# A change to a kernel

A Trainium2 kernel in raw Bass. Each change is traced through the code before it is run; then its result is given, and at the end why.

## The inputs

From the reference program:

~~~python
D_MODEL = 2048
BATCH = 1
SEQ = 256
DEPTH = 2
HEAD_DIM = 128
DN_HEADS = 6
DN_CONV = 4
DN_CHUNK = 64
POOL_WINDOWS = (2, 4, 8, 16)
POOL_GROUPS = 4
POOL_GROUP_DIM = 128
SWA_HEADS = 6
SWA_KV_HEADS = 2
SWA_WINDOW = 128
SWA_BLOCK = 128
ROPE_THETA = 10000.0
D_FF = 5632
FFN_CONV = 3
NORM_EPS = 1e-6
DN_W = DN_HEADS * HEAD_DIM
POOL_W = POOL_GROUPS * POOL_GROUP_DIM
SWA_W = SWA_HEADS * HEAD_DIM
SWA_KV_W = SWA_KV_HEADS * HEAD_DIM
MIX_W = DN_W + POOL_W + SWA_W
IN_SIZES = (3 * DN_W, DN_W, DN_HEADS, DN_HEADS, POOL_W, SWA_W, SWA_KV_W, SWA_KV_W)
IN_W = int(sum(IN_SIZES))
IN_OFFSETS = tuple(int(v) for v in np.cumsum(IN_SIZES)[:-1])
kernel_name = "hybrid_parallel_heads_deltanet_pool_swa"
_drawn_inputs = setup_inputs
def setup_inputs(seed: int = 0) -> dict:
    key = jax.random.key(seed)
    ks = jax.random.split(key, 24)
    f32 = jnp.float32
    def nrm(k, shape, scale):
        return jax.random.normal(k, shape, f32) * scale
    def gain(k, shape):
        return 1.0 + 0.02 * jax.random.normal(k, shape, f32)
    x = jax.random.normal(ks[0], (BATCH, SEQ, D_MODEL), f32)
    offs = jax.random.randint(ks[1], (BATCH, 1), 0, 1024)
    positions = (offs + jnp.arange(SEQ)[None, :]).astype(jnp.int32)
    dt = jnp.exp(jax.random.uniform(ks[2], (DEPTH, DN_HEADS), f32, math.log(1e-3), math.log(1e-1)))
    return {
        "x": x,
        "positions": positions,
        "norm_mix_pre": gain(ks[3], (DEPTH, D_MODEL)),
        "w_in": nrm(ks[4], (DEPTH, D_MODEL, IN_W), D_MODEL ** -0.5),
        "dn_conv_w": nrm(ks[5], (DEPTH, DN_CONV, 3 * DN_W), DN_CONV ** -0.5),
        "dn_a_log": jnp.log(jax.random.uniform(ks[6], (DEPTH, DN_HEADS), f32, 1.0, 16.0)),
        "dn_dt_bias": dt + jnp.log(-jnp.expm1(-dt)),
        "dn_norm_w": gain(ks[7], (DEPTH, HEAD_DIM)),
        "pool_w": nrm(ks[8], (DEPTH, POOL_GROUPS, POOL_GROUP_DIM, POOL_GROUP_DIM), POOL_GROUP_DIM ** -0.5),
        "pool_scale": gain(ks[9], (DEPTH, POOL_W)),
        "swa_sinks": nrm(ks[10], (DEPTH, SWA_HEADS), 1.0),
        "w_out": nrm(ks[11], (DEPTH, MIX_W, D_MODEL), MIX_W ** -0.5),
        "norm_mix_post": gain(ks[12], (DEPTH, D_MODEL)),
        "norm_ffn_pre": gain(ks[13], (DEPTH, D_MODEL)),
        "ffn_w_up": nrm(ks[14], (DEPTH, D_MODEL, 2 * D_FF), D_MODEL ** -0.5),
        "ffn_conv_w": nrm(ks[15], (DEPTH, FFN_CONV, 2 * D_FF), FFN_CONV ** -0.5),
        "ffn_conv_b": nrm(ks[16], (DEPTH, 2 * D_FF), 0.01),
        "ffn_w_down": nrm(ks[17], (DEPTH, D_FF, D_MODEL), D_FF ** -0.5),
        "norm_ffn_post": gain(ks[18], (DEPTH, D_MODEL)),
    }
def setup_inputs(seed=0):
    import zlib
    import numpy as np
    out = dict(_drawn_inputs(seed))
    spreads = {}
    factors = {'dn_norm_w': 3.948, 'pool_scale': 3.342, 'ffn_conv_b': 4.825, 'norm_ffn_post': 3.385}
    for name, (base, spread) in spreads.items():
        noise = np.random.default_rng([zlib.crc32(name.encode()), seed]).standard_normal(out[name].shape)
        drawn = base * np.exp(spread * noise) if base else spread * noise
        out[name] = jnp.asarray(drawn.astype(out[name].dtype))
    for name, factor in factors.items():
        out[name] = (out[name] * factor).astype(out[name].dtype)
    return out
~~~

## The kernel

This version passes the check below. Parts that the changes do not touch are left out, as marked.

~~~python
from contextlib import ExitStack
import concourse.bass as bass
import numpy as np
from concourse import mybir
F32 = mybir.dt.float32
F32R = mybir.dt.float32r
I32 = mybir.dt.int32
ALU = mybir.AluOpType
ACT = mybir.ActivationFunctionType
AX = mybir.AxisListType
P = 128
D = 2048
T = 256
TT = T // P
KT = D // P
DEPTH = 2
HD = 128
DN_H = 6
DN_TILES = 3 * DN_H
DN_TAPS = 4
# ... lines 21 to 23 left out
NPOOL = 4
SWA_H, SWA_KV = 6, 2
REP = SWA_H // SWA_KV
FF = 5632
FT = FF // P
FFN_TAPS = 3
# ... lines 30 to 33 left out
COL_BA = COL_Z + DN_H * HD
COL_POOL = COL_BA + 2 * DN_H
COL_SQ = COL_POOL + NPOOL * P
# ... lines 37 to 42 stand in the diff
SUBS = 4 * PAIRS
# ... lines 44 to 49 left out
R_PRE, R_FFN, R_DNC, R_PS = 0, KT, 2 * KT, 2 * KT + DN_TAPS * DN_TILES
R_DNW = R_PS + NPOOL
R_ONE = R_DNW + 1
R_FC = R_ONE
R_FB = R_FC + FFN_TAPS * 2 * FT
R_ALL = R_FB + 2 * FT
FROWS = R_ALL - R_ONE
C_ID, C_U, C_LS, C_BD = 0, P, 2 * P, 3 * P
# ... lines 58 to 61 left out
C_ALL = C_SGN + 1
# ... lines 63 to 80 left out
def trunk(nc, a, out):
    with ExitStack() as ctx:
        def sb(name, shape, dt=F32):
            return ctx.enter_context(nc.sbuf_tensor(name, shape, dt))
        used = {}
        def sem(name):
            if name not in used:
# ... lines 88 to 111 stand in the diff
        gtmp = sb("gtmp", [P, 4, DN_H, TT])
        ba = sb("ba", [P, TT, NBA])
        vec = sb("vec", [P, 11, 4])
        soft = sb("soft", [P, 4, REP, 2])
        mhalf = sb("mhalf", [P, 16])
        ps = ctx.enter_context(nc.psum_tensor("ps", [P, 8, 512], F32))
        ident = const[:, C_ID:C_ID + P]
        upper = const[:, C_U:C_U + P]
        lower = const[:, C_LS:C_LS + P]
        block = const[:, C_BD:C_BD + P]
# ... lines 122 to 128 stand in the diff
        pw, pw_t, inv, attn, u_m, w_t, o_m = q_s, k_s, v_s, qn, qd, kn, e1
        v_new, state = vs[:, 0:256], vs[:, 256:512]
        rope_x, roped = scr[:, 0:2, :].rearrange("p a (b n) -> p (a b) n", n=T), scr[:, 2:4, :].rearrange("p a (b n) -> p (a b) n", n=T)
# ... lines 132 to 145 left out
        raw_b = raw[:, :, :].rearrange("p s (k n) -> p s k n", n=D)
# ... lines 147 to 153 stand in the diff
        blk = ctx.enter_context(nc.Block())
# ... lines 155 to 157 left out
        A_PAIRS = N_IN + N_UP
        def sub_count(l, q, j=0):
            return l * SUBS + 8 * j + (4 * q + 8)
        def gates_act(act, l):
            act.wait_ge(sem("gate_x"), l + 1)
            act.activation(gtmp[:, 1], gtmp[:, 0], ACT.Abs).then_inc(sem("gate_abs"), 1)
# ... lines 164 to 170 stand in the diff
            act.wait_ge(sem("gate_sums"), l + 1)
            act.activation(gate[:, 3], gate[:, 1], ACT.Exp)
            act.activation(gate[:, 4], gtmp[:, 3], ACT.Exp)
            act.activation(gate[:, 5:7].rearrange("p v h t -> p (v h t)"), ps[:, 7, 24:48],
                           ACT.Exp).then_inc(sem("gate_exp"), 1)
        def swa_act(act, l, kv, more, init):
            v = l * SWA_KV + kv + 1
            act.wait_ge(sem("v_turned"), v)
            act.activation(v_tok, ps[:, 2, 0:T], ACT.Copy).then_inc(sem("v_tok_ready"), 1)
# ... lines 180 to 186 left out
            act.activation(soft[:, 2], soft[:, 2], ACT.Exp).then_inc(sem("exps_done"), 1)
# ... lines 188 to 195 left out
        def pool_act(act, l):
# ... lines 197 to 203 stand in the diff
            for dst, t0 in ((q_s, T_QKV), (k_s, T_QKV + DN_H), (v_s, T_QKV + 2 * DN_H)):
                act.activation(dst, act_t[:, bass.ds(2 * g + (2 * ahead + t0), 2), :].rearrange("p a n -> p (a n)"),
                               ACT.Silu).then_inc(sem("dn_silued"), 1)
        def delta_act(act, l, g, more, init, ahead):
# ... lines 208 to 212 left out
            hold(act, sem("evacuated"), l * A_PAIRS + 4 * g + (P_GROUP + 4 + 2))
# ... lines 214 to 217 left out
            for i, dst in enumerate((kn_t, qn_t, qd_t)):
                act.wait_ge(sem("normed_turned"), 3 * v - 2 + i)
                act.activation(dst, ps[:, 5 + i, :], ACT.Copy).then_inc(sem("normed_copied"), 1)
# ... lines 221 to 223 left out
            act.activation(e2, e2, ACT.Exp).then_inc(sem("decayed"), 1)
# ... lines 225 to 227 left out
            act.activation(pw_t, ps[:, 5, :], ACT.Copy).then_inc(sem("nt_copied"), 1)
            more(5)
            for k in range(5):
                act.wait_ge(sem("squared"), 5 * v - 4 + k)
                act.activation(pw, ps[:, 3, :], ACT.Copy).then_inc(sem("pw_copied"), 1)
# ... lines 233 to 237 left out
            act.activation(u_m, ps[:, 5, :], ACT.Copy).then_inc(sem("u_copied"), 1)
# ... lines 239 to 246 left out
            more(15)
# ... lines 248 to 254 stand in the diff
            dve.tensor_scalar(gtmp[:, 0], gtmp[:, 0], 0.0, None, ALU.max)
            dve.wait_ge(sem("gate_ln"), l + 1)
            dve.tensor_scalar(gtmp[:, 2], gtmp[:, 2], 1.0, None, ALU.add)
            dve.drain()
            dve.tensor_tensor(gtmp[:, 0], gtmp[:, 0], gtmp[:, 1], ALU.add)
# ... lines 260 to 266 stand in the diff
            dve.tensor_copy(gate[:, 1].rearrange("p h t -> p (h t)"), ps[:, 7, 0:12])
# ... lines 268 to 271 left out
        def rope_dve(dve, l, kv):
# ... lines 273 to 282 left out
            dve.tensor_tensor(roped, roped, rope_x, ALU.add).then_inc(sem("roped"), 1)
        def swa_dve(dve, l, kv, more, finish):
            v = l * SWA_KV + kv + 1
            dve.wait_ge(sem("scores_done"), v)
            dve.scalar_tensor_tensor(prob, ps[:, 3:6, 0:3 * P], QSCALE,
                                     const[:, C_SWA:C_SWA + 3 * P].unsqueeze(1).broadcast_to([P, REP, 3 * P]),
                                     ALU.mult, ALU.add)
            dve.drain()
# ... lines 291 to 297 stand in the diff
            dve.tensor_tensor(soft[:, 2], sinks, soft[:, 0], ALU.subtract)
# ... lines 299 to 321 left out
        def delta_dve(dve, l, g, more, finish, windowed=lambda: None):
# ... lines 323 to 419 left out
            more(14, 15)
# ... lines 421 to 427 stand in the diff
            gm = gate[:, 0].rearrange("p h t -> p (h t)")
            chunk0, chunk1 = (block[:, CH * c:CH * c + 1].broadcast_to([P, P]) for c in range(2))
# ... lines 430 to 432 left out
        def swa_pe(pe, l, kv, more):
            v = l * SWA_KV + kv + 1
            pe.wait_ge(sem("swa_out"), v)
            pe.wait_ge(sem("evacuated"), l * A_PAIRS + 5)
# ... lines 437 to 455 left out
            for i in range(REP):
                bank, c = 3 + i // 2, (i % 2) * T
                pt = prob_t[:, i, :]
                pe.matmul(ps[:, bank, c:c + P], v_tok[:, 0:P], pt[:, 0:P], start=i != 1, stop=True,
                          skip_group_check=True)
                pe.matmul(ps[:, bank, c + P:c + T], v_tok[:, 0:P], pt[:, P:2 * P], start=False, stop=False,
                          skip_group_check=True)
                ins = pe.matmul(ps[:, bank, c + P:c + T], v_tok[:, P:T], pt[:, 2 * P:3 * P], start=False,
                                stop=True, skip_group_check=True)
            ins.then_inc(sem("pv_done"), 1)
# ... lines 466 to 471 stand in the diff
            ins.then_inc(sem("pool_mixed"), 1)
        def delta_pe(pe, l, g, more, tail=lambda: None):
# ... lines 474 to 478 left out
            def turn(bank, src):
                for m in range(4):
                    ins = pe.transpose(ps[:, bank, m * P:(m + 1) * P], mats(src)[:, m, :], ident)
                return ins
            v = l * NG + g + 1
            for i, src in enumerate((q_s, k_s, v_s)):
                pe.wait_ge(sem("dn_silued"), 4 * v - 3 + i)
                turn(2 + i, src).then_inc(sem("qkv_turned"), 1)
            more(0, 1)
            pe.wait_ge(sem("delta_out"), v)
            for i, src in enumerate((kn, qn, qd)):
                pe.wait_ge(sem("normed"), 3 * v - 2 + i)
                turn(5 + i, src).then_inc(sem("normed_turned"), 1)
# ... lines 492 to 557 left out
            pe.wait_ge(sem("o_ready"), v)
# ... lines 559 to 568 stand in the diff
            def form_a(l, q, j, w, col):
                pair(l, q, j, raw_a[:, q % 2, :, :],
                     w[at(l), :, :, bass.ds(col, 256)].rearrange("l p k n -> (l p) k n"))
            def form_b(l, q, j, w, k):
                pair(l, q, j, raw_b[:, q % 2, :, :],
                     w[at(l), :, bass.ds(k, 2), :].rearrange("l p k n -> (l p) k n"))
# ... lines 575 to 601 stand in the diff
                with sp.Fori(0, NG) as g:
# ... lines 603 to 609 left out
                sp.wait_ge(sem("mixed"), l + 2)
# ... lines 611 to 614 left out
                sp.wait_ge(sem("x_new"), 16 * l + 16)
# ... lines 616 to 619 left out
            for t in range(TT):
                sp.wait_ge(sem("x_new"), 16 * DEPTH + 4 * (t + 1))
# ... lines 622 to 624 left out
        def _(pool):
            pool.memset(mhalf[:], -0.5).then_inc(sem("mhalf_set"), 1)
            pool.wait_ge(sem("mhalf_set"), 1)
            def root(dst, src, n, of, value, done):
                pool.wait_ge(sem(of), value)
                pool.tensor_tensor(dst, src, mhalf[:, 0:n], ALU.pow).then_inc(sem(done), 1)
# ... lines 631 to 634 left out
            def windows(l):
                hold(pool, sem("evacuated"), l * A_PAIRS + (N_IN + 2))
# ... lines 637 to 642 left out
                for i in range(1, NPOOL):
                    src, dst = win[i % 2], win[(i + 1) % 2]
# ... lines 645 to 648 left out
                for g in range(NPOOL):
# ... lines 650 to 656 stand in the diff
                         8, "qk_ms", l * NG + g + 1, "qk_rs")
# ... lines 658 to 666 left out
        def _(act):
# ... lines 668 to 670 left out
            def hi_part(l, q, j, s):
                if s == 0:
                    act.wait_ge(landed[q % 2], l * (PAIRS // 2 * 16) + 16 * j + 16 * (q // 2 + 1))
                act.wait_ge(sub_used, l * SUBS + 8 * j + ((s + 1) if q == 1 else (4 * q + s + 1)))
                act.activation(w_hi[:, s, :], raw[:, q % 2, s * 1024:(s + 1) * 1024], ACT.Copy).then_inc(hi_done, 1)
            def pre_norm(l, f, col, hi_next):
                if f == 1:
                    hi_next(0)
# ... lines 679 to 688 stand in the diff
                    act.wait_ge(sem("h_turned"), 16 * l + (8 * f + b + 1))
# ... lines 690 to 696 stand in the diff
            def post_norm(l, q_last):
                for n, bank in enumerate(BANK_ORDER):
                    if n % 4 == 0:
                        act.drain()
                        act.wait_ge(sub_used, sub_count(l, q_last) - (1 if n == 0 else 0))
                    act.activation(squares[:, n % 4, :], ps[:, bank, :], ACT.Square,
                                   accum_out=small[:, bank:bank + 1]).then_inc(sem("post_sq"), 1)
            def x_hi(l, q, j, k, subs=None):
                act.wait_ge(sub_used, l * SUBS + 8 * j + (4 * q if subs is None else subs + 4))
                act.activation(h_hi[:, 2 * (q % 2):2 * (q % 2) + 2, :], act_t[:, bass.ds(k, 2), :],
                               ACT.Copy).then_inc(sem("x_hi_done"), 1)
            def form_b(l, base, n):
                with act.Fori(0, n // 2 - 1) as j:
# ... lines 710 to 725 stand in the diff
                def more_of(q, j, part_at=ALL_PLACES):
# ... lines 727 to 730 left out
                def conv_init(q, j, tile):
                    act.wait_ge(sub_used, sub_count(l, q, j))
# ... lines 733 to 739 stand in the diff
                    def init(i):
                        if 2 * kv + i < 3:
# ... lines 742 to 762 left out
                def ffn_init(l, j, ab):
                    act.wait_ge(sub_used, sub_count(l, P_UP + ab, j))
                    if ab == 0:
# ... lines 766 to 773 stand in the diff
                    act.activation(y_ab[:, 0, :, :], y_ab[:, 0, :, :], ACT.Silu).then_inc(sem("silued"), 1)
# ... lines 775 to 793 left out
                act.wait_ge(sem("hidden"), l * (FT // 2) + (FT // 2 + 1))
# ... lines 795 to 797 left out
        def _(dve):
# ... lines 799 to 801 left out
            def lo_part(l, q, j, s):
                dve.wait_ge(hi_done, l * SUBS + 8 * j + (4 * q + s + 1))
                dve.tensor_tensor(w_lo[:, s, :], raw[:, q % 2, s * 1024:(s + 1) * 1024],
                                  w_hi[:, s, :].bitcast(F32), ALU.subtract).then_inc(lo_done, 1)
            def mean(kind, l, f, t, ssq, ms):
# ... lines 807 to 809 left out
                dve.tensor_scalar(small[:, ms + t:ms + t + 1], small[:, ssq + 16 + t:ssq + 17 + t], 1.0 / D, EPS,
                                  ALU.mult, ALU.add).then_inc(sem(kind + "_ms"), 1)
# ... lines 812 to 834 stand in the diff
                        lo_next(b // 2 + 1)
            def post_norm(l, f):
# ... lines 837 to 845 left out
                for t in range(TT):
                    dve.wait_ge(sem("post_rs"), 4 * l + (2 * f + t + 1))
                    for c in range(4):
                        xc = x[:, t, c * 512:(c + 1) * 512]
                        dve.scalar_tensor_tensor(xc, h_tok[:, t, c * 512:(c + 1) * 512], small[:, 44 + t:45 + t], xc,
# ... lines 851 to 858 stand in the diff
                dve.tensor_tensor(h_lo[:, sl, :], act_t[:, bass.ds(k, 2), :], h_hi[:, sl, :].bitcast(F32),
                                  ALU.subtract).then_inc(sem("x_lo_done"), 1)
            def form_b(l, base, n, f):
                with dve.Fori(0, n // 2 - 1) as j:
# ... lines 863 to 868 stand in the diff
                dve.drain().then_inc(sem(name), n)
            dve.wait_ge(sem("const_in"), 16)
            dve.wait_ge(sem("pos_in"), 16)
# ... lines 872 to 885 left out
            dve.tensor_scalar(sin_t[:], sin_t[:], const[:, C_SGN:C_SGN + 1], None, ALU.mult)
# ... lines 887 to 905 stand in the diff
                                    ps[:, q % 2, :]).then_inc(sem("evacuated"), 1)
                for i, (_, tile) in enumerate(HEAD):
# ... lines 908 to 913 stand in the diff
                        decays_dve(dve, l)
# ... lines 915 to 919 left out
                def conv_taps(q, j, inits, tile):
                    dve.wait_ge(sem("conv_init"), l * 9 + inits)
                    for k in range(1, DN_TAPS):
                        if k > 1:
                            dve.drain()
                        for i in range(2):
# ... lines 926 to 932 stand in the diff
                    def finish(i):
                        if 2 * kv + i < 3:
# ... lines 935 to 939 left out
                with dve.Fori(0, NG - 1) as g:
                    def finish(i):
# ... lines 942 to 944 left out
                        else:
                            dve.wait_ge(sub_used, sub_count(l, q, 2 * g))
                            dve.tensor_scalar(
                                act_t[:, bass.ds(2 * g + (T_Z + 2), 2), :].rearrange("p a n -> p (a n)"),
                                ps[:, q % 2, :], 1.0, None, ALU.mult).then_inc(sem("evacuated"), 1)
# ... lines 950 to 970 left out
                def taps(l, j, ab):
                    dve.wait_ge(sem("ffn_init"), l * N_UP + 2 * j + (ab + 1))
                    for k in range(1, FFN_TAPS):
                        if k > 1:
                            dve.drain()
                        for i in range(2):
# ... lines 977 to 983 stand in the diff
                    taps(l, j, 0)
# ... lines 985 to 994 left out
                    dve.wait_ge(sem("silued"), l * (FT // 2) + j + 1)
# ... lines 996 to 1007 left out
        def _(pe):
            def three(dst, w, wl, xs, xl, start):
                pe.matmul(dst, w, xs, start=start, stop=False, skip_group_check=True)
                pe.matmul(dst, w, xl, start=False, stop=False, skip_group_check=True)
                return pe.matmul(dst, wl, xs, start=False, stop=True, skip_group_check=True)
# ... lines 1013 to 1015 left out
            def part_a(l, q, j, n, s, after_norm=None):
                if after_norm is not None:
                    hold(pe, sem("h_lo_done"), 16 * l + (8 * after_norm + 2 * s + 2))
                if s == 0:
                    pe.wait_ge(sem("evacuated"), l * A_PAIRS + 2 * j + (n + 1))
                pe.wait_ge(lo_done, l * SUBS + 8 * j + (4 * q + s + 9))
# ... lines 1022 to 1026 left out
                ins.then_inc(sub_used, 1)
            def gate_pair(l):
                pe.wait_ge(sem("evacuated"), l * A_PAIRS + 1)
                pe.wait_ge(lo_done, l * SUBS + 12)
# ... lines 1031 to 1041 stand in the diff
                    if first and f == 0 and s == 1:
                        hold(pe, sem("pool_out"), l + 1)
                        hold(pe, sem("delta_out"), l * NG + NG + 1)
                    if first and f == 1 and s == 1:
                        hold(pe, sem("evacuated"), l * A_PAIRS + (N_IN + N_UP + 2))
                    pe.wait_ge(lo_done, l * SUBS + 8 * j + (4 * q + s + 9))
                    k = 2 * (q % 2) + s // 2
                    for t in range(TT):
                        tok = slice(t * P, (t + 1) * P)
                        for c in range(2):
                            dst = ps[:, bank_of(t, 2 * (s % 2) + c), :]
                            w, wl = (v[:, s, 512 * c:512 * (c + 1)] for v in (w_hi, w_lo))
                            ins = three(dst, h_hi[:, k, tok], h_lo[:, k, tok], w, wl, first and s < 2)
                    ins.then_inc(sub_used, 1)
            def form_b(l, base, n, f):
                for i in range(2):
                    pair_b(l, base + i, 0, i, f, i == 0)
                with pe.Fori(0, n // 2 - 1) as j:
# ... lines 1060 to 1093 stand in the diff
                    def more(*places):
# ... lines 1095 to 1106 left out
                with pe.Fori(0, N_UP // 2 - 1) as j:
# ... lines 1108 to 1114 stand in the diff
        "pool_scale", "swa_sinks", "w_out", "norm_mix_post", "norm_ffn_pre", "ffn_w_up", "ffn_conv_w",
        "ffn_conv_b", "ffn_w_down", "norm_ffn_post"]
# ... lines 1117 to 1123 stand in the diff
        arrays["in_" + name] = v
        aps[name] = nc.dram_tensor("in_" + name, v.shape, mybir.dt.from_np(v.dtype), kind="ExternalInput").ap()
    arrays["in_consts"] = constants()
    aps["consts"] = nc.dram_tensor("in_consts", (P, C_ALL), F32, kind="ExternalInput").ap()
# ... lines 1128 to 1131 left out
~~~

## The check

Each version is built for the chip and then run in the instruction-level simulator with its race detector on. The run must end, and the outputs must be finite and agree with the reference within bounds. A version can fail by a data race, a semaphore race, a deadlock, NaN or inf, wrong values, a read of memory that it has not written, or a refusal by the build. The simulator fills memory that was never written with NaN and refuses most reads of bytes that still belong to an earlier tile.

## Change 1, to the kernel above

~~~diff
--- before.py
+++ after.py
@@ -37,6 +37,7 @@
 COL_SK = COL_SQ + SWA_H * HD
 COL_SV = COL_SK + SWA_KV * HD
 NBA = 2 * DN_H
+GW_ALL = KT * NBA + P - NBA
 N_IN, N_OUT, N_UP, N_DOWN = 20, KT // 2, 2 * FT // 2, FT // 2
 P_IN, P_OUT, P_UP, P_DOWN = 0, N_IN, N_IN + N_OUT, N_IN + N_OUT + N_UP
 PAIRS = P_DOWN + N_DOWN
@@ -88,24 +89,26 @@
                 used[name] = ctx.enter_context(nc.semaphore(name))
             return used[name]
         x = sb("x", [P, TT, D])
-        h_hi = sb("h_hi", [P, KT, T], F32R)
-        h_lo = sb("h_lo", [P, KT, T], F32R)
+        h_both = sb("h_both", [P, KT, 2, T], F32R)
+        h_hi, h_lo = h_both[:, :, 0, :], h_both[:, :, 1, :]
         raw = sb("raw", [P, 2, 4096])
         w_hi = sb("w_hi", [P, 4, 1024], F32R)
         w_lo = sb("w_lo", [P, 4, 1024], F32R)
-        gw = sb("gw", [P, KT * NBA])
-        gw_hi = sb("gw_hi", [P, KT * NBA], F32R)
-        gw_lo = sb("gw_lo", [P, KT * NBA], F32R)
+        gw = sb("gw", [P, GW_ALL])
+        gw_hi = sb("gw_hi", [P, GW_ALL], F32R)
+        gw_lo = sb("gw_lo", [P, GW_ALL], F32R)
+        gate_half = sb("gate_half", [P, T])
+        gate_rows = sb("gate_rows", [P, T])
         act_t = sb("act_t", [P, FT, T])
         scr = sb("scratch", [P, 18, 512])
         const = sb("const", [P, C_ALL])
         cos_t = sb("cos_t", [P, T])
         sin_t = sb("sin_t", [P, T])
-        rows1 = sb("rows1", [P, P])
-        rows2 = sb("rows2", [P, 3, P])
-        par = sb("par", [P, R_ALL])
+        rows1 = sb("rows1", [P, DEPTH, P])
+        rows2 = sb("rows2", [P, DEPTH, 3, P])
+        par_all = sb("par", [P, DEPTH, R_ALL])
         pool_w = sb("pool_w", [P, NPOOL, P])
-        heads = sb("heads", [P, 3, DN_H])
+        heads_all = sb("heads", [P, DEPTH, 3, DN_H])
         small = sb("small", [P, 64])
         gate = sb("gate", [P, 7, DN_H, TT])
         gate_g = sb("gate_g", [P, 7, 4])
@@ -122,7 +125,6 @@
         h_tok = scr[:, 0:8, :].rearrange("p a (b n) -> p (a b n)", b=1).rearrange("p (t d) -> p t d", t=TT)
         w_post = scr[:, 8:12, :]
         squares = scr[:, 12:16, :]
-        roots = scr[:, 17, 0:TT * P].rearrange("p (t n) -> p t n", t=TT)
         y_ab = scr[:, 16:18, :].rearrange("p a (b n) -> p a b n", b=2)
         (q_s, k_s, v_s, z_s, qn, qd, kn, kbeg, kdec, vb, kn_t, qn_t, qd_t, e1, e2, vs, gb) = (
             scr[:, i, :] for i in range(17))
@@ -147,7 +149,7 @@
         landed = [sem("landed0"), sem("landed1")]
         hi_done, lo_done, sub_used = sem("hi_done"), sem("lo_done"), sem("sub_used")
         def at(l):
-            return bass.ds(l, 1)
+            return slice(l, l + 1)
         def hold(eng, s, value):
             eng.wait_ge(s, value)
             eng.sem_inc(sem("passed"), 1)
@@ -164,7 +166,7 @@
             act.drain()
             act.activation(gtmp[:, 1], gtmp[:, 1], ACT.Exp, scale=-1.0)
             act.activation(gtmp[:, 2], ba[:, :, 0:DN_H].rearrange("p t h -> p h t"), ACT.Exp, scale=-1.0)
-            act.activation(heads[:, 0, :], heads[:, 0, :], ACT.Exp)
+            act.activation(heads_all[:, l, 0, :], heads_all[:, l, 0, :], ACT.Exp)
             act.drain()
             act.activation(gtmp[:, 1], gtmp[:, 1], ACT.Ln, bias=1.0).then_inc(sem("gate_ln"), 1)
         def decays_act(act, l):
@@ -197,7 +199,7 @@
             act.wait_ge(sem("pool_mixed"), l + 1)
             for g in range(NPOOL):
                 ins = act.activation(act_t[:, T_POOL + g, :], ps[:, g // 2, (g % 2) * T:(g % 2 + 1) * T],
-                                     ACT.Copy, scale=par[:, R_PS + g:R_PS + g + 1])
+                                     ACT.Copy, scale=par_all[:, l, R_PS + g:R_PS + g + 1])
             ins.then_inc(sem("pool_out"), 1)
         def silu_qkv(act, l, g, ahead=0):
             hold(act, sem("evacuated"), l * A_PAIRS + 4 * g + (4 * ahead + P_GROUP + 3 + 2))
@@ -248,7 +250,7 @@
         def gate_x_dve(dve, l):
             dve.drain()
             dve.tensor_tensor(gtmp[:, 0], ba[:, :, DN_H:NBA].rearrange("p t h -> p h t"),
-                              heads[:, 1, :].unsqueeze(2).broadcast_to([P, DN_H, TT]), ALU.add)
+                              heads_all[:, l, 1, :].unsqueeze(2).broadcast_to([P, DN_H, TT]), ALU.add)
             dve.drain().then_inc(sem("gate_x"), 1)
         def gates_dve(dve, l):
             dve.wait_ge(sem("gate_abs"), l + 1)
@@ -260,7 +262,7 @@
             dve.reciprocal(gate[:, 2], gtmp[:, 2])
             dve.drain()
             dve.scalar_tensor_tensor(gate[:, 0], gtmp[:, 0], -1.0,
-                                     heads[:, 0, :].unsqueeze(2).broadcast_to([P, DN_H, TT]), ALU.mult, ALU.mult)
+                                     heads_all[:, l, 0, :].unsqueeze(2).broadcast_to([P, DN_H, TT]), ALU.mult, ALU.mult)
             dve.drain().then_inc(sem("gate_g_ready"), 1)
         def decays_dve(dve, l):
             dve.wait_ge(sem("gate_summed"), l + 1)
@@ -291,7 +293,7 @@
             dve.tensor_reduce(soft[:, 0, :, 0], prob[:, :, 0:P], AX.X, ALU.max)
             dve.tensor_reduce(soft[:, 0, :, 1], prob[:, :, P:3 * P], AX.X, ALU.max)
             dve.drain()
-            sinks = heads[:, 2, 3 * kv:3 * kv + 3].unsqueeze(2).broadcast_to([P, REP, 2])
+            sinks = heads_all[:, l, 2, 3 * kv:3 * kv + 3].unsqueeze(2).broadcast_to([P, REP, 2])
             dve.tensor_tensor(soft[:, 0], soft[:, 0], sinks, ALU.max)
             dve.drain()
             dve.tensor_scalar(soft[:, 1], soft[:, 0], -1.0, None, ALU.mult)
@@ -421,7 +423,7 @@
             finish(3)
             dve.wait_ge(sem("o_turned"), v)
             dve.scalar_tensor_tensor(act_t[:, bass.ds(2 * g + T_DN, 2), :].rearrange("p a n -> p (a n)"),
-                                     ps[:, 5, :], par[:, R_DNW:R_DNW + 1], z_s, ALU.mult, ALU.mult)
+                                     ps[:, 5, :], par_all[:, l, R_DNW:R_DNW + 1], z_s, ALU.mult, ALU.mult)
             dve.drain().then_inc(sem("delta_out"), 1)
         def gates_pe(pe, l):
             pe.wait_ge(sem("gate_g_ready"), l + 1)
@@ -466,6 +468,7 @@
             more(6, 7)
         def pool_pe(pe, l):
             pe.wait_ge(sem("pooled"), l + 1)
+            pe.wait_ge(sem("pool_w_in"), 16 * (l + 1))
             for g in range(NPOOL):
                 ins = pe.matmul(ps[:, g // 2, (g % 2) * T:(g % 2 + 1) * T], pool_w[:, g, :],
                                 win[(g + 1) % 2][:, g, 16:], start=True, stop=True)
@@ -559,10 +562,8 @@
             turn(5, o_m).then_inc(sem("o_turned"), 1)
         @blk.sync
         def _(sp):
-            sp.dma_start(const[:], a["consts"]).then_inc(sem("const_in"), 16)
-            sp.dma_start(scr[:, 0, 0:T].bitcast(I32),
-                         a["positions"].broadcast_to([P, T])).then_inc(sem("pos_in"), 16)
-            sp.dma_start(x[:], a["x"].rearrange("b (t p) d -> p (b t) d", p=P)).then_inc(sem("x_in"), 16)
+            for t in range(TT):
+                sp.dma_start(x[:, t, :], a["x"][0, t * P:(t + 1) * P, :]).then_inc(sem(f"x_in{t}"), 16)
             def pair(l, q, j, dst, src):
                 sp.wait_ge(lo_done, l * SUBS + 8 * j + (4 * q + 4))
                 sp.dma_start(dst, src).then_inc(landed[q % 2], 16)
@@ -575,27 +576,10 @@
             def post_weights(l, name):
                 sp.dma_start(w_post.rearrange("p a n -> p (a n)"),
                              a[name][at(l), :].broadcast_to([P, D])).then_inc(sem("post_w_in"), 16)
-            with sp.Fori(0, DEPTH) as l:
+            for l in range(DEPTH):
                 sp.wait_ge(sem("mixed"), l + 1)
-                dnc = a["dn_conv_w"].rearrange("l k (r c) -> l (k r) c", c=P)
-                loads = [(rows1[r:r + n, :], v[at(l), :, :].rearrange("l r c -> (l r) c")) for r, n, v in (
-                    (R_PRE, KT, a["norm_mix_pre"].rearrange("l (r c) -> l r c", c=P)),
-                    (R_FFN, KT, a["norm_ffn_pre"].rearrange("l (r c) -> l r c", c=P)),
-                    (R_DNC, DN_TAPS * DN_TILES, dnc),
-                    (R_PS, NPOOL, a["pool_scale"].rearrange("l (r c) -> l r c", c=P)),
-                    (R_DNW, 1, a["dn_norm_w"].rearrange("l (r c) -> l r c", c=P)))]
-                fc = a["ffn_conv_w"].rearrange("l k (r c) -> l (k r) c", c=P)
-                fb = a["ffn_conv_b"].rearrange("l (r c) -> l r c", c=P)
-                loads += [(rows2[p0:p0 + r1 - r0, b, :], src[at(l), r0:r1, :].rearrange("l r c -> (l r) c"))
-                          for src, r0, r1, b, p0 in ((fc, 0, 128, 0, 0), (fc, 128, 256, 1, 0),
-                                                     (fc, 256, 264, 2, 0), (fb, 0, 88, 2, 8))]
-                loads += [(heads[:, i, :], a[name][at(l), :].broadcast_to([P, DN_H]))
-                          for i, name in enumerate(("dn_a_log", "dn_dt_bias", "swa_sinks"))]
-                loads.append((pool_w[:], a["pool_w"][at(l)].rearrange("l g c d -> (l c) g d")))
-                assert len(loads) == N_PARAM_DMAS
-                for dst, src in loads:
-                    sp.dma_start(dst, src).then_inc(sem("params_in"), 16)
-                pair(l, 0, 0, gw[:].rearrange("p (k n) -> p k n", n=NBA),
+                sp.dma_start(pool_w[:], a["pool_w"][at(l)].rearrange("l g c d -> (l c) g d")).then_inc(sem("pool_w_in"), 16)
+                pair(l, 0, 0, gw[:, 0:KT * NBA].rearrange("p (k n) -> p k n", n=NBA),
                      w_in[at(l), :, :, COL_BA:COL_BA + NBA].rearrange("l p k n -> (l p) k n"))
                 for i, (col, _) in enumerate(HEAD):
                     form_a(l, 1 + i, 0, w_in, col)
@@ -650,7 +634,7 @@
                     w = win[(g + 1) % 2][:, g, 16:32]
                     pool.tensor_tensor(w, w, const[:, C_COR + 16 * g:C_COR + 16 * (g + 1)], ALU.mult)
                 pool.drain().then_inc(sem("pool_sums"), 1)
-            with pool.Fori(0, DEPTH) as l:
+            for l in range(DEPTH):
                 norm_roots("pre", l, 0, 48, 52)
                 with pool.Fori(0, NG - 1) as g:
                     root(vec[:, 2:4, :].rearrange("p a n -> p (a n)"), vec[:, 0:2, :].rearrange("p a n -> p (a n)"),
@@ -679,10 +663,16 @@
                     hi_next(1)
                 for t in range(TT):
                     act.drain()
+                    if l == 0 and f == 0:
+                        act.wait_ge(sem(f"x_in{t}"), 16)
                     for c in range(4):
-                        act.wait_ge(sem("x_new"), 16 * l + (8 * f + 4 * t + c + 1))
+                        if l > 0 or f > 0:
+                            act.wait_ge(sem("x_new"), 16 * l + (8 * f + 4 * t + c + 1))
                         act.activation(squares[:, c, :], x[:, t, c * 512:(c + 1) * 512], ACT.Square,
                                        accum_out=small[:, 8 + 4 * t + c:9 + 4 * t + c]).then_inc(sem("pre_sq"), 1)
+                if f == 0:
+                    act.wait_ge(landed[0], l * (PAIRS // 2 * 16) + 16)
+                    act.activation(gw_hi[:], gw[:], ACT.Copy).then_inc(hi_done, 4)
                 hi_next(0 if f == 0 else 2)
                 hi_next(1 if f == 0 else 3)
                 for b in range(8):
@@ -690,7 +680,7 @@
                     for i in range(2):
                         k = 2 * b + i
                         ins = act.activation(h_hi[:, k, :], ps[:, b, i * T:(i + 1) * T], ACT.Copy,
-                                             scale=par[:, col + k:col + k + 1])
+                                             scale=par_all[:, l, col + k:col + k + 1])
                     ins.then_inc(sem("h_hi_done"), 1)
                     if f == 0 and b in (1, 3):
                         hi_next(2 + b // 2)
@@ -710,16 +700,38 @@
                     for i in range(2):
                         x_hi(l, base + 2 + i, j, 4 * j + (4 + 2 * i))
                         hi(l, base + 2 + i, j)
+            act.dma_start(const[:], a["consts"]).then_inc(sem("const_in"), 16)
+            act.dma_start(scr[:, 0, 0:T].bitcast(I32),
+                          a["positions"].broadcast_to([P, T])).then_inc(sem("pos_in"), 16)
+            dnc = a["dn_conv_w"].rearrange("l k (r c) -> l (k r) c", c=P)
+            fc = a["ffn_conv_w"].rearrange("l k (r c) -> l (k r) c", c=P)
+            fb = a["ffn_conv_b"].rearrange("l (r c) -> l r c", c=P)
+            for l in range(DEPTH):
+                loads = [(rows1[r:r + n, l, :], v[l]) for r, n, v in (
+                    (R_PRE, KT, a["norm_mix_pre"].rearrange("l (r c) -> l r c", c=P)),
+                    (R_FFN, KT, a["norm_ffn_pre"].rearrange("l (r c) -> l r c", c=P)),
+                    (R_DNC, DN_TAPS * DN_TILES, dnc),
+                    (R_PS, NPOOL, a["pool_scale"].rearrange("l (r c) -> l r c", c=P)),
+                    (R_DNW, 1, a["dn_norm_w"].rearrange("l (r c) -> l r c", c=P)))]
+                loads += [(rows2[p0:p0 + r1 - r0, l, b, :], src[l, r0:r1, :])
+                          for src, r0, r1, b, p0 in ((fc, 0, 128, 0, 0), (fc, 128, 256, 1, 0),
+                                                     (fc, 256, 264, 2, 0), (fb, 0, 88, 2, 8))]
+                loads += [(heads_all[:, l, i, :], a[name][at(l), :].broadcast_to([P, DN_H]))
+                          for i, name in enumerate(("dn_a_log", "dn_dt_bias", "swa_sinks"))]
+                assert len(loads) == N_PARAM_DMAS
+                for dst, src in loads:
+                    act.dma_start(dst, src).then_inc(sem("params_in"), 16)
+            act.wait_ge(sem("pad_set"), 1)
             act.wait_ge(sem("angle_ready"), 1)
             act.activation(sin_t[:], scr[:, 1, 0:T], ACT.Sin).then_inc(sem("sined"), 1)
             act.activation(cos_t[:], scr[:, 1, 0:T], ACT.Sin, scale=0.5).then_inc(sem("sined"), 1)
-            with act.Fori(0, DEPTH) as l:
-                act.wait_ge(landed[0], l * (PAIRS // 2 * 16) + 16)
-                act.activation(gw_hi[:], gw[:], ACT.Copy).then_inc(hi_done, 4)
+            for l in range(DEPTH):
                 pre_norm(l, 0, R_PRE, lambda s: hi_part(l, 1, 0, s))
+                act.wait_ge(sub_used, sub_count(l, 0))
+                act.activation(gate_half[0:NBA, :], ps[0:NBA, 0, T:2 * T], ACT.Copy).then_inc(sem("gate_half"), 1)
                 for q in range(2, P_GROUP + 1):
                     hi(l, q)
-                    if q == 2:
+                    if q == 3:
                         gates_act(act, l)
                     if q == P_GROUP:
                         decays_act(act, l)
@@ -733,7 +745,7 @@
                     for i in range(2):
                         ins = act.activation(act_t[:, bass.ds(tile + (T_QKV + i), 1), :].rearrange("p a n -> p (a n)"),
                                              ps[:, q % 2, i * T:(i + 1) * T], ACT.Copy,
-                                             scale=par[:, bass.ds(tile + (R_DNC + 3 * DN_TILES + i), 1)])
+                                             scale=par_all[:, l, bass.ds(tile + (R_DNC + 3 * DN_TILES + i), 1)])
                     ins.then_inc(sem("conv_init"), 1)
                 for kv in range(SWA_KV):
                     q = P_GROUP + 2 * kv
@@ -766,8 +778,8 @@
                         act.wait_ge(sem("hidden"), l * (FT // 2) + j + 1)
                     for i in range(2):
                         ins = act.activation(y_ab[:, ab, i, :], ps[:, ab, i * T:(i + 1) * T], ACT.Identity,
-                                             scale=par[:, bass.ds(2 * j + (R_FC + 2 * 2 * FT + ab * FT + i), 1)],
-                                             bias=par[:, bass.ds(2 * j + (R_FB + ab * FT + i), 1)])
+                                             scale=par_all[:, l, bass.ds(2 * j + (R_FC + 2 * 2 * FT + ab * FT + i), 1)],
+                                             bias=par_all[:, l, bass.ds(2 * j + (R_FB + ab * FT + i), 1)])
                     ins.then_inc(sem("ffn_init"), 1)
                 def silu(l, j):
                     act.wait_ge(sem("evacuated"), l * A_PAIRS + 2 * j + (N_IN + 1 + 2))
@@ -812,23 +824,27 @@
             def pre_mean(l, f, t):
                 dve.wait_ge(sem("pre_sq"), 16 * l + (8 * f + 4 * t + 4))
                 mean("pre", l, f, t, 8, 48)
-            def pre_root(l, f, t):
+            def pre_scale(l, f, t):
                 dve.wait_ge(sem("pre_rs"), 4 * l + (2 * f + t + 1))
-                dve.tensor_scalar(roots[:, t, :], ident, small[:, 52 + t:53 + t], None,
-                                  ALU.mult).then_inc(sem("h_ready"), 1)
+                for c in range(4):
+                    dve.tensor_scalar(h_tok[:, t, c * 512:(c + 1) * 512], x[:, t, c * 512:(c + 1) * 512],
+                                      small[:, 52 + t:53 + t], None, ALU.mult).then_inc(sem("h_ready"), 1)
             def pre_norm(l, f, col, lo_next):
                 if f == 0:
                     pre_mean(l, f, 0)
-                    pre_root(l, f, 0)
+                    pre_scale(l, f, 0)
                 pre_mean(l, f, 1)
-                pre_root(l, f, 1)
+                pre_scale(l, f, 1)
+                if f == 0:
+                    dve.wait_ge(hi_done, l * SUBS + 4)
+                    dve.tensor_tensor(gw_lo[:], gw[:], gw_hi[:].bitcast(F32), ALU.subtract).then_inc(lo_done, 4)
                 lo_next(0)
                 for b in range(8):
                     dve.wait_ge(sem("h_hi_done"), 16 * l + (8 * f + b + 1))
                     for i in range(2):
                         k = 2 * b + i
                         ins = dve.scalar_tensor_tensor(h_lo[:, k, :], ps[:, b, i * T:(i + 1) * T],
-                                                       par[:, col + k:col + k + 1], h_hi[:, k, :].bitcast(F32),
+                                                       par_all[:, l, col + k:col + k + 1], h_hi[:, k, :].bitcast(F32),
                                                        ALU.mult, ALU.subtract)
                     ins.then_inc(sem("h_lo_done"), 1)
                     if b % 2 == 1 and b < 7:
@@ -851,8 +867,8 @@
                                                  ALU.mult, ALU.add).then_inc(sem("x_new"), 1)
                         if f == 0 and t == 1 and c == 1:
                             pre_mean(l, 1, 0)
-                        if f == 0 and t == 1 and c == 2:
-                            pre_root(l, 1, 0)
+                        if f == 0 and t == 1 and c == 3:
+                            pre_scale(l, 1, 0)
             def x_lo(l, q, j, k, f, m):
                 dve.wait_ge(sem("x_hi_done"), l * (N_OUT + N_DOWN) + f * N_OUT + 2 * j + (m + 1))
                 sl = slice(2 * (q % 2), 2 * (q % 2) + 2)
@@ -863,6 +879,7 @@
                     for i in range(2):
                         x_lo(l, base + 2 + i, j, 4 * j + (4 + 2 * i), f, 2 + i)
                         lo(l, base + 2 + i, j)
+            dve.memset(gw[:], 0.0).then_inc(sem("pad_set"), 1)
             dve.memset(small[:], 0.0)
             dve.drain().then_inc(lo_done, 8)
             for name, n in (("evacuated", 2), ("mixed", 1), ("hidden", 1), ("swa_out", 1), ("delta_out", 1)):
@@ -887,19 +904,17 @@
             dve.tensor_tensor(cos_t[:], cos_t[:], cos_t[:], ALU.mult)
             dve.drain()
             dve.tensor_scalar(cos_t[:], cos_t[:], -2.0, 1.0, ALU.mult, ALU.add)
-            dve.wait_ge(sem("x_in"), 16)
             dve.drain().then_inc(sem("x_new"), 8)
-            with dve.Fori(0, DEPTH) as l:
-                dve.wait_ge(sem("params_turned"), l + 1)
-                dve.tensor_copy(par[:, 0:R_ONE], ps[:, 0, 0:R_ONE])
-                dve.tensor_copy(par[:, R_ONE:R_ALL], ps[:, 1, 0:FROWS])
-                dve.drain().then_inc(sem("par_ready"), 1)
-                dve.wait_ge(hi_done, l * SUBS + 4)
-                dve.tensor_tensor(gw_lo[:], gw[:], gw_hi[:].bitcast(F32), ALU.subtract).then_inc(lo_done, 4)
+            dve.wait_ge(sem("params_turned"), 1)
+            for l in range(DEPTH):
+                dve.tensor_copy(par_all[:, l, 0:R_ONE], ps[:, l, 0:R_ONE])
+                dve.tensor_copy(par_all[:, l, R_ONE:R_ALL], ps[:, 2 + l, 0:FROWS])
+            dve.drain().then_inc(sem("par_ready"), 1)
+            for l in range(DEPTH):
                 pre_norm(l, 0, R_PRE, lambda s: lo_part(l, 1, 0, s))
-                dve.wait_ge(sub_used, sub_count(l, 0))
-                dve.tensor_copy(ba[:].rearrange("p t n -> p (t n)"), ps[:, 0, 0:2 * NBA]).then_inc(sem("evacuated"), 1)
-                gate_x_dve(dve, l)
+                dve.wait_ge(sem("gate_half"), l + 1)
+                dve.tensor_tensor(gate_rows[0:NBA, :], ps[0:NBA, 0, 0:T], gate_half[0:NBA, :], ALU.add)
+                dve.drain().then_inc(sem("evacuated"), 1)
                 def copy_out(q, tile):
                     dve.wait_ge(sub_used, sub_count(l, q))
                     dve.tensor_copy(act_t[:, tile:tile + 2, :].rearrange("p a n -> p (a n)"),
@@ -908,6 +923,10 @@
                     lo(l, 2 + i)
                     copy_out(1 + i, tile)
                     if i == 0:
+                        dve.wait_ge(sem("gates_turned"), l + 1)
+                        dve.tensor_copy(ba[:].rearrange("p t n -> p (t n)"), ps[:, 7, 64:64 + 2 * NBA])
+                        gate_x_dve(dve, l)
+                    if i == 1:
                         gates_dve(dve, l)
                     if i == 3:
                         rope_dve(dve, l, 0)
@@ -926,7 +945,7 @@
                             y = act_t[:, bass.ds(tile + (T_QKV + i), 1), k:T].rearrange("p a n -> p (a n)")
                             ins = dve.scalar_tensor_tensor(
                                 y, ps[:, q % 2, i * T:(i + 1) * T - k],
-                                par[:, bass.ds(tile + (R_DNC + (3 - k) * DN_TILES + i), 1)], y, ALU.mult, ALU.add)
+                                par_all[:, l, bass.ds(tile + (R_DNC + (3 - k) * DN_TILES + i), 1)], y, ALU.mult, ALU.add)
                     ins.then_inc(sem("evacuated"), 1)
                 for kv in range(SWA_KV):
                     q = P_GROUP + 2 * kv
@@ -977,7 +996,7 @@
                             y = y_ab[:, ab, i, k:T]
                             ins = dve.scalar_tensor_tensor(
                                 y, ps[:, ab, i * T:(i + 1) * T - k],
-                                par[:, bass.ds(2 * j + (R_FC + (2 - k) * 2 * FT + ab * FT + i), 1)], y,
+                                par_all[:, l, bass.ds(2 * j + (R_FC + (2 - k) * 2 * FT + ab * FT + i), 1)], y,
                                 ALU.mult, ALU.add)
                     ins.then_inc(sem("evacuated"), 1)
                 def up_step(l, j, last):
@@ -1031,11 +1050,18 @@
                 for k in range(KT):
                     if k % 4 == 0:
                         hold(pe, sem("h_lo_done"), 16 * l + k // 2 + 2)
-                    for t in range(TT):
-                        dst, tok, c = ps[:, 0, t * NBA:(t + 1) * NBA], slice(t * P, (t + 1) * P), slice(NBA * k, NBA * (k + 1))
-                        ins = three(dst, h_hi[:, k, tok], h_lo[:, k, tok], gw_hi[:, c], gw_lo[:, c],
-                                    k == 0 and t == 0)
+                    c = slice(NBA * k, NBA * k + P)
+                    pe.matmul(ps[:, 0, :], gw_hi[:, c], h_both[:, k, :, :].rearrange("p a n -> p (a n)"),
+                              start=k == 0, stop=False, skip_group_check=True)
+                    ins = pe.matmul(ps[:, 0, 0:T], gw_lo[:, c], h_hi[:, k, :], start=False, stop=k == KT - 1,
+                                    skip_group_check=True)
                 ins.then_inc(sub_used, 4)
+            def gate_turn(l):
+                pe.wait_ge(sem("evacuated"), l * A_PAIRS + 3)
+                for t in range(TT):
+                    ins = pe.transpose(ps[:, 7, 64 + t * NBA:64 + (t + 1) * NBA],
+                                       gate_rows[0:NBA, t * P:(t + 1) * P], ident[0:NBA, 0:NBA])
+                ins.then_inc(sem("gates_turned"), 1)
             def pair_b(l, q, j, m, f, first):
                 pe.wait_ge(sem("x_lo_done"), l * (N_OUT + N_DOWN) + f * N_OUT + 2 * j + (m + 1))
                 for s in range(4):
@@ -1060,34 +1086,32 @@
                     for i in range(2):
                         pair_b(l, base + 2 + i, j, 2 + i, f, False)
             def pre_norm(l, f):
-                def turn(b, t):
-                    for i in range(2):
-                        k = 2 * b + i
-                        ins = pe.matmul(ps[:, b, i * T + t * P:i * T + (t + 1) * P], x[:, t, k * P:(k + 1) * P],
-                                        roots[:, t, :], start=True, stop=True)
-                    return ins
-                pe.wait_ge(sem("h_ready"), 4 * l + (2 * f + 1))
-                for b in range(4):
-                    turn(b, 0)
-                pe.wait_ge(sem("h_ready"), 4 * l + (2 * f + 2))
-                for b in range(8):
-                    if b >= 4:
-                        turn(b, 0)
-                    turn(b, 1).then_inc(sem("h_turned"), 1)
+                def turn(t, c):
+                    pe.wait_ge(sem("h_ready"), 16 * l + (8 * f + 4 * t + c + 1))
+                    for k in range(4 * c, 4 * c + 4):
+                        ins = pe.transpose(ps[:, k // 2, k % 2 * T + t * P:k % 2 * T + (t + 1) * P],
+                                           h_tok[:, t, k * P:(k + 1) * P], ident)
+                        if t == 1 and k % 2 == 1:
+                            ins.then_inc(sem("h_turned"), 1)
+                for t in range(TT):
+                    for c in range(4):
+                        turn(t, c)
             pe.nop().then_inc(sub_used, 4)
             pe.wait_ge(sem("const_in"), 16)
-            with pe.Fori(0, DEPTH) as l:
-                pe.wait_ge(sem("params_in"), l * (16 * N_PARAM_DMAS) + 16 * N_PARAM_DMAS)
-                pe.wait_ge(sem("x_new"), 16 * l + 4)
-                pe.transpose(ps[:, 0, 0:R_ONE], rows1[0:R_ONE, :], ident[0:R_ONE, 0:R_ONE])
+            pe.wait_ge(sem("params_in"), DEPTH * 16 * N_PARAM_DMAS)
+            for l in range(DEPTH):
+                pe.transpose(ps[:, l, 0:R_ONE], rows1[0:R_ONE, l, :], ident[0:R_ONE, 0:R_ONE])
                 for b, n in ((0, P), (1, P), (2, FROWS - 2 * P)):
-                    ins = pe.transpose(ps[:, 1, b * P:b * P + n], rows2[0:n, b, :], ident[0:n, 0:n])
-                ins.then_inc(sem("params_turned"), 1)
-                pe.wait_ge(sem("par_ready"), l + 1)
+                    ins = pe.transpose(ps[:, 2 + l, b * P:b * P + n], rows2[0:n, l, b, :], ident[0:n, 0:n])
+            ins.then_inc(sem("params_turned"), 1)
+            pe.wait_ge(sem("par_ready"), 1)
+            for l in range(DEPTH):
                 pre_norm(l, 0)
                 gate_pair(l)
                 for q in range(1, P_GROUP):
                     pair_a(l, q, 0, q)
+                    if q == 1:
+                        gate_turn(l)
                     if q == 4:
                         gates_pe(pe, l)
                 def more_of(q, j, part_at=ALL_PLACES):
@@ -1108,7 +1132,7 @@
                     pair_a(l, P_UP + 2, j, N_IN + 2)
                     pair_a(l, P_UP + 3, j, N_IN + 3)
                 form_b(l, P_DOWN, N_DOWN, 1)
-N_PARAM_DMAS = 13
+N_PARAM_DMAS = 12
 TWO_PI = (6.28125, 0.0019354820251464844, -1.7484555314695172e-07)
 PI_IN = 3.1415925
 _INS = ["x", "positions", "norm_mix_pre", "w_in", "dn_conv_w", "dn_a_log", "dn_dt_bias", "dn_norm_w", "pool_w",
@@ -1117,7 +1141,7 @@
 def kernel(**inputs):
     import concourse.bacc as bacc
     from concourse.bass_utils import run_bass_kernel_spmd
-    nc = bacc.Bacc("TRN2", target_bir_lowering=False, num_devices=1)
+    nc = bacc.Bacc("TRN2", target_bir_lowering=False, num_devices=1, dynamic_dma_scratch_size=1024)
     arrays, aps = {}, {}
     for name in _INS:
         v = np.ascontiguousarray(inputs[name])
~~~

### Trace

1. Inventory.
- `GW_ALL` = 192+128-12 = 308.
- `h_both` interleaves `h_hi`/`h_lo`. The gw buffers grow; `gate_half` and `gate_rows` are new. rows1, rows2, par and heads gain a DEPTH axis; `roots` goes.
- `at(l)` becomes a slice, and every engine's layer loop becomes Python.
- `pool_w` gets its own semaphore `pool_w_in`; x loads in two DMAs `x_in0`/`x_in1`; const, positions and parameters load from ACT.
- ACT makes `gw_hi` after the squares, copies `gate_half`, and moves gates_act to q==3.
- DVE: `pre_scale` writes `h_tok`, h_ready becomes 4 per call, gw is memset, parameters are copied once, the gate sum goes to `gate_rows`, and `ba` comes from bank 7.
- PE: the gate product has gw stationary, `gate_turn` is new, x turns by transposes of `h_tok`, parameters turn once into banks 0-3.
- N_PARAM_DMAS is 12 and the DMA scratch is 1024.

2. Space. New bytes per partition: x 16384, h_both 32768, raw 32768, w 32768, gw 3696, gate rows 2048, act_t 45056, scr 36864, const about 3850, cos/sin 2048, rows 4096, par 3688, pool_w 2048, heads 144, and small ones about 1330. This is about 219550. 224 KiB minus 16 KiB leaves about 208 KiB, so the old scratch would not hold it. With `dynamic_dma_scratch_size=1024` taken as bytes per partition, the limit is about 228350 and the sum fits by over 8 KB. The Trainium skill (SBUF) ties the carveout to SWDGE descriptor rings; the printed code issues DMAs only from sp and act, so no descriptors need it.

3. Parameters. Per layer 5+4+3 = 12 loads, two layers 24, and 384 increments; PE waits `DEPTH * 16 * N_PARAM_DMAS` = 384, the full total. R_ONE = 32+72+4+1 = 109, FROWS = 264+88 = 352. Layer 0 uses banks 0 and 2, layer 1 banks 1 and 3, each at most 352 columns. rows2 block 2 has 8+88 = 96 rows written and 352-256 = 96 read. DVE copies after `params_turned`, drains, and incs `par_ready`; PE waits it before overwriting banks. ACT first reads par_all after h_turned, which follows par_ready on PE. ACT reads heads_all after gate_x, which follows params_turned on DVE. Ordered.

4. x in layer 0. ACT waits `x_in{t}` before the squares; DVE reads x in pre_scale after `pre_rs`, behind pre_sq of that t. Does ACT now write `small` before DVE's memset? ACT has waited `angle_ready`, and DVE passes memset and drain at its start. The initial `x_new` of 8 still serves f=1: it waits 9..16, and post_norm f=0 supplies them. Layer 1, f=0 waits 17..24, supplied by f=1 of layer 0.

5. `h_tok` is scr 0:8. At layer 0, slots 0 and 1 held positions and the angle, read by ACT's Sin. DVE's `cos_t*cos_t` and the sin scaling precede pre_scale; the wait for `sined` is in left-out lines, and the multiply of cos_t cannot be right without it. In post_norm, `pre_scale(l,1,0)` at t=1, c=3 writes h_tok[:,0], whose last readers are the t=0 instructions, which DVE has seen complete through x_new, ACT's squares and the `pre_sq` wait in `pre_mean(l,1,0)`; pre_scale writes h_tok[:,1] only in pre_norm, after the `pre_sq` wait of t=1, which covers its last reader in the same way. The x[:,0] it reads was seen complete through x_new, pre_sq, pre_rs. Squares are in 12:16 and w_post in 8:12, disjoint.

6. h_ready: 8 per norm, 16 per layer. PE waits 16l+8f+4t+c+1: first 1, middle (l=0,f=1,t=0,c=0) 9, last 32. All agree. h_turned increments for t=1 and odd k: 8 per norm, at k=2b+1, after both t's of bank b in PE order. ACT waits b+1, DVE follows h_hi_done, so no bank has two engines.

7. Can the t=0 transposes, which now touch all eight banks early, hit banks that post_norm still reads? pre_scale(l,1,0) stands after DVE's wait for `post_rs` of t=1, which needs the ACT sums of that half, and ACT takes its squares in order. DVE's own PSUM reads lie in lines left out, ahead of the t loop in queue order. For f=0 of layer 1 it is later still. No overlap shows.

8. gw. DVE memsets gw, then drains into lo_done 8; SP's gw DMA waits lo_done 4, so it comes after the memset. ACT copies all 308 columns after landed[0] 16 and pad_set. In layer 1 the padding stays zero. hi_done +4 comes before hi_part of q=1, and DVE waits l*SUBS+4, then lo_done reaches 12, which gate_pair waits.

9. Gate product. k=0 reads columns 0:128, k=15 reads 180:308, inside 308. Rows 12..127 of the output are finite junk never read. Moving `h_both[:,k]` is 2x256 = 512 contiguous, one bank. The start flag at k=0 covers the bank; the gw_lo product adds on 0:T. Waits: k=0 asks h_lo_done 2 (b=0,1, k up to 3), k=12 asks 8. Bank 0's h readers are done by then. T:2T never gets stop=True; the Trainium skill (PSUM) says last_mm has no observable effect, and group checks are skipped here. hi*hi + lo*hi + hi*lo matches the former three products.

10. Evacuation. ACT waits sub_used 8 (initial 4 plus 4), copies ps[0:12,0,256:512]; DVE waits gate_half, adds with one PSUM input, drains, evacuated becomes 3. gate_turn waits 3; pair 2 for bank 0 also needs 3. gate_turn writes bank 7, columns 64:88; h_lo_done 8 was seen already. gates_pe later writes the same bank only after gate_g_ready, which follows DVE's `ba` copy. The transpose of [12,128] by a 12x12 identity gives [128,12], matching `p t n`. gate_x_dve drains before it reads ba.

11. Deadlock walk. PE: gate, pair 1 (lo parts 0..3 issued within pre_norm), gate_turn, pair 2. ACT: gate_half, hi(2) as pair 1 is used, hi(3) as pair 2 is used, then gates_act. DVE: sum, lo(2), copy_out(1), wait gates_turned, gate_x, lo(3), copy_out(2), gates_dve. Pair 2 needs lo(2) and evacuated 3, both ahead of DVE's gates_turned wait. gates_act needs gate_x, which precedes lo(3). gates_dve waits ACT after hi(3), which needs only pair 2. PE's gates_pe after pair 4 comes later than all. No cycle, in layer 1 as well.

12. pool_w. The DMA follows mixed l+1, the same guard its predecessor had, and at l=1 that means layer 0's mixing is over; PE waits 16 then 32. SP's layer 1 DMA lies far behind waits on PE's progress, so 16 is not met by a mixture.

13. Views. `h_hi[:, 2*(q%2):..., :]` keeps shape [P,2,T]; the bitcast is same-width. `v[l]` and `src[l, r0:r1, :]` have two dims matching rows1 and rows2. Among the removed waits, DVE's x_in and PE's x_new are replaced through ACT and h_ready.

14. Weighing: no fault was found. The riskiest new access is PE's early t=0 write of all banks at f=1, closed by the `post_rs` wait for t=1 in front of `pre_scale(l, 1, 0)`. The scratch size and the unstopped half bank are residual doubts. The forecast is a pass.

Verdict before the run: it passes the check (chance of passing: 84 in 100).

### Result

The version passed the check. It also gave the right result on a Trainium2 chip.

## Why change 1 passed

A near version failed with a semaphore race:

~~~text
SemaphoreRace: Activation (I-593) waits for semaphore $105 x_in >= 16, which can be met by SP (I-52) (incremented it to 16) and also by SP (I-53) (incremented it to 32): on hardware the wait may pass after either.
~~~

From that version to this one:

~~~diff
--- before.py
+++ after.py
@@ -564,5 +564,5 @@
         def _(sp):
             for t in range(TT):
-                sp.dma_start(x[:, t, :], a["x"][0, t * P:(t + 1) * P, :]).then_inc(sem("x_in"), 16)
+                sp.dma_start(x[:, t, :], a["x"][0, t * P:(t + 1) * P, :]).then_inc(sem(f"x_in{t}"), 16)
             def pair(l, q, j, dst, src):
                 sp.wait_ge(lo_done, l * SUBS + 8 * j + (4 * q + 4))
@@ -665,5 +665,5 @@
                     act.drain()
                     if l == 0 and f == 0:
-                        act.wait_ge(sem("x_in"), 16 * (t + 1))
+                        act.wait_ge(sem(f"x_in{t}"), 16)
                     for c in range(4):
                         if l > 0 or f > 0:
~~~

The change splits the load of x into two DMAs. It could most easily have broken where ACT squares the first half while the second is still in flight. The deciding lines are `.then_inc(sem(f"x_in{t}"), 16)` on SP and `act.wait_ge(sem(f"x_in{t}"), 16)` on ACT. Each semaphore has one DMA, and 16 is its full count, so the wait can be met only when that half has landed.

The near version used one `x_in` for both DMAs and waited `16 * (t + 1)`. Its message says that the wait for 16 can be met by SP (I-52) and also by SP (I-53). SP issues both with nothing between them. The Trainium skill's DMA page states the rule: engines finish independently, so increments of a second DMA can fill the count of the first, and each in-flight buffer needs its own semaphore. ACT could then square parts of `x[:, 0, :]` that had not landed. The wait for 32 is the full total of both and is sound; so is PE's single wait for `DEPTH * 16 * N_PARAM_DMAS` = 384 over 24 parameter loads.

DVE reads x behind `pre_sq` and `pre_rs`, so ACT's wait covers it too. The near version on a chip: not run.

The trace in hindsight. The forecast was right. Step 4 decided the point that the near version breaks, but it only records that ACT waits `x_in{t}`; it never asks whether one count could be met by either DMA. Step 12 does ask that of `pool_w_in`, and step 3 has the full total of 384 for the parameters. Step 14 ranks the early t=0 transposes as the riskiest access instead. Step 5 rests on a left-out `sined` wait, and step 7 on left-out PSUM reads in post_norm. The pass settles both for the simulator, together with the two doubts of step 14, the smaller scratch and the half bank without a stop; the chip run also gave the right result.

To carry over. When one DMA is split into several whose waits are partial, check that each partial wait has a semaphore of its own, or that every later DMA on the shared semaphore is ordered after that wait or after the completion of the DMAs it counts, because a shared count below the full total can otherwise be filled by a later DMA's increments.
